# A change to a kernel

A Trainium2 kernel in Tile. Each change is traced through the code before it is run; then its result is given, and at the end why.

## The inputs

From the reference program:

~~~python
D_MODEL = 2048
BATCH = 1
SEQ = 256
DEPTH = 1
MEM_LEN = 256
EPS = 1e-6
DN_HEADS = 8
DN_DK = 128
DN_DV = 128
DN_CONV = 4
DN_CHUNK = 64
SWA_HEADS = 8
SWA_KV_HEADS = 2
SWA_DH = 64
WINDOW = 128
SB_HEADS = 4
SB_DH = 128
SB_BLOCK = 128
X_HEADS = 4
X_DH = 128
D_FF = 4096
FFN_CONV = 3
N_BRANCH = 3
DN_QK_WIDTH = DN_HEADS * DN_DK
DN_WIDTH = DN_HEADS * DN_DV
SWA_WIDTH = SWA_HEADS * SWA_DH
SWA_KV_WIDTH = SWA_KV_HEADS * SWA_DH
SB_WIDTH = SB_HEADS * SB_DH
X_WIDTH = X_HEADS * X_DH
IN_SIZES = (2 * DN_QK_WIDTH + DN_WIDTH, DN_WIDTH, DN_HEADS, DN_HEADS, SWA_WIDTH, 2 * SWA_KV_WIDTH, 3 * SB_WIDTH, N_BRANCH * D_MODEL)
IN_COLS = sum(IN_SIZES)
CHUNK = 64
MIX_WIDTH = D_MODEL
POOL_WIDTH = MIX_WIDTH // 2
POOL_WINDOWS = (2, 4, 8, 16)
POOL_GROUP = POOL_WIDTH // len(POOL_WINDOWS)
HGRN_WIDTH = MIX_WIDTH - POOL_WIDTH
HGRN_HEAD_DIM = 128
HGRN_HEADS = HGRN_WIDTH // HGRN_HEAD_DIM
IN_WIDTH = POOL_WIDTH + 4 * HGRN_WIDTH
D_FF_2 = 4 * D_MODEL
def setup_inputs(seed=0):
    out = dict(first_inputs(seed))
    for name, value in second_inputs(seed + 1).items():
        if name != "x":
            out[name + "_2"] = value
    return out
def setup_inputs(seed=0):
    import zlib
    import numpy as np
    out = dict(_drawn_inputs(seed))
    spreads = {}
    factors = {'dn_norm': 6.478,
     'swa_sinks': 4.309,
     'norm_xattn': 8.0,
     'norm_mem': 8.0,
     'norm_ffn': 3.002,
     'pool_b_2': 4.996}
    for name, (base, spread) in spreads.items():
        noise = np.random.default_rng([zlib.crc32(name.encode()), seed]).standard_normal(out[name].shape)
        drawn = base * np.exp(spread * noise) if base else spread * noise
        out[name] = jnp.asarray(drawn.astype(out[name].dtype))
    for name, factor in factors.items():
        out[name] = (out[name] * factor).astype(out[name].dtype)
    return out
~~~

## The kernel

This version passes the check below. Parts that the changes do not touch are left out, as marked.

~~~python
import math
from contextlib import ExitStack
import numpy as np
import concourse.bass as bass
from concourse import mybir
from concourse._compat import with_exitstack
F32 = mybir.dt.float32
F32R = mybir.dt.float32r
I32 = mybir.dt.int32
U32 = mybir.dt.uint32
AF = mybir.ActivationFunctionType
ALU = mybir.AluOpType
AX = mybir.AxisListType
T = 256
D = 2048
EPS = 1e-6
NEG = -1e30
DLEV = (2, 4, 8, 16, 32, 64)
HLEV = (1, 2, 4, 8, 16, 32, 64)
def _consts():
    p = np.arange(128)[:, None]
    f = np.arange(128)[None, :]
# ... lines 23 to 51 left out
_COFF, _CARR = _consts()
_VECS = [
# ... lines 54 to 59 left out
_VOFF = {}
# ... lines 61 to 64 left out
_VN = _n
@with_exitstack
def tile_kernel(ctx, tc, a, out, dbg=None):
    nc = tc.nc
    V, S, G, PE = nc.vector, nc.scalar, nc.gpsimd, nc.tensor
    PSUM = bass.MemoryType.PSUM
    ctx.enter_context(tc.manual_schedule())
    cp = ctx.enter_context(tc.tile_pool(name="cp", bufs=1))
    wp = ctx.enter_context(tc.tile_pool(name="wp", bufs=3))
    tp = ctx.enter_context(tc.tile_pool(name="tp", bufs=2))
    psg = ctx.enter_context(tc.tile_pool(name="psg", bufs=3, space=PSUM))
    pss = ctx.enter_context(tc.tile_pool(name="pss", bufs=5, space=PSUM))
    cst = [cp.tile([128, _CARR[0].shape[1]], F32, name="cst0"), None, None]
    vec = cp.tile([128, _VN], F32, name="vec")
    def C(k):
        g, o, n = _COFF[k]
        return cst[g][:, o:o + n]
    def W(k):
        o, n = _VOFF[k]
        return vec[:, o:o + n]
    class Operand:
        def __init__(self, *octets):
            self.octets = octets
            self.ok = [False] * (8 * len(octets))
        def __getitem__(self, k):
            if isinstance(k, slice):
                o = k.start // 8
                assert (k.stop - 1) // 8 == o
                return self.octets[o][:, k.start - 8 * o:k.stop - 8 * o]
            return self.octets[k // 8][:, k % 8]
    def octet(pool, name, tag=None):
        return pool.tile([128, 8, 2, T], F32R, name=name, tag=tag or name)
    P0 = (octet(cp, "P0a"), octet(cp, "P0b"))
    P1 = (octet(cp, "P1a"), octet(cp, "P1b"))
    def cs(c):
        return slice(128 * c, 128 * c + 128)
    LOGEXP = "natural_log_exp_and_others"
    cur = [None]
    def table(f):
        t = LOGEXP if f in (AF.Exp, AF.Ln) else f
        if t != cur[0]:
            if t is LOGEXP:
                S.preload_act_table_set(t)
            else:
                S.preload_act_table(f)
            cur[0] = t
    def act(o, i, f, **kw):
        table(f)
        return S.activation(o, i, f, **kw)
    def bc(ap, shape):
        return ap.to_broadcast(shape)
    def dump(name, ap):
        if dbg is not None and name in dbg:
            nc.sync.dma_start(dbg[name], ap)
    active = []
    def spawn(gen, wait=1):
        active.append([gen, wait])
    def slot(n=1):
        for _ in range(n):
            for t in list(active):
                t[1] -= 1
                if t[1] <= 0:
                    try:
                        t[1] = next(t[0]) or 1
                    except StopIteration:
                        active.remove(t)
    class Lane:
        def __init__(self):
            self.todo, self.busy = [], False
        def add(self, gen):
            self.todo.append(gen)
            if not self.busy:
                self.busy = True
                spawn(self.go())
        def go(self):
            while self.todo:
                yield from self.todo.pop(0)
            self.busy = False
    def until(done):
        n = 0
        while not done():
            slot()
            n += 1
            assert n < 5000
    def drain():
        until(lambda: not active)
    order = []
    def plan(name, first, n):
        order.extend((name, first + i) for i in range(n))
# ... lines 154 to 177 left out
    NW = len(order)
    raws, splits = {}, {}
    st = {"load": 0, "split": 0, "next": 0}
    LOOK = 3
    def load():
# ... lines 183 to 185 left out
        r = wp.tile([128, 2, 8, 128], F32, name="wr", tag="wr", bufs=LOOK)
        name, idx = order[i]
        assert order[i + 1] == (name, idx + 1) and idx % 2 == 0
        src = a[name][idx // 2]
# ... lines 190 to 198 left out
    def split_hi():
        i = st["split"]
        if i >= NW:
            return None
        st["split"] += 1
        r = raws.pop(i)
        h = wp.tile([128, 8, 128], F32R, name="wh", tag="wh", bufs=3)
        l = wp.tile([128, 8, 128], F32R, name="wl", tag="wl", bufs=3)
        S.activation(h, r, AF.Copy)
        splits[i] = (h, l)
        return i, r, h, l
    def split_lo(w, half):
        if w is None:
            return
        i, r, h, l = w
        s = slice(4 * half, 4 * half + 4)
        V.tensor_sub(l[:, s], r[:, s], h[:, s].bitcast(F32))
        if half == 1 and i % 2 == 1 and i >= 1:
            load()
    def split_now():
        w = split_hi()
        split_lo(w, 0)
        split_lo(w, 1)
    def mm(o, h, l, A, start, stop):
        both = A.rearrange("p a t -> p (a t)")
        if stop:
            PE.matmul(o[:, T:2 * T], l, A[:, 0], start=False, stop=False)
            PE.matmul(o, h, both, start=False, stop=True)
        else:
            PE.matmul(o, h, both, start=start, stop=False)
            PE.matmul(o[:, T:2 * T], l, A[:, 0], start=False, stop=False)
    banks = {"open": 0}
    def bank(name="pg"):
        until(lambda: banks["open"] < 3)
        banks["open"] += 1
        return psg.tile([128, 2 * T], F32, name=name, tag="g")
    def free(p):
        banks["open"] -= 1
    class Chunk:
        def __init__(self):
            i = st["next"]
            st["next"] += 1
            self.h, self.l = splits.pop(i)
            self.n = 0
            self.w = None
        def block(self, n=1):
            for _ in range(n):
                self.n += 1
                if self.n == 1:
                    self.w = split_hi()
                elif self.n == 5:
                    split_lo(self.w, 0)
                elif self.n == 7:
                    split_lo(self.w, 1)
                slot()
    def wait_for(A, k):
        until(lambda: A.ok[k])
    def gemm(A, nchunk=2, K0=0, o=None, first=True, last=True):
        o = bank() if o is None else o
        for c in range(nchunk):
            w = Chunk()
            for k in range(8):
                kk = K0 + 8 * c + k
                wait_for(A, kk)
                mm(o, w.h[:, k], w.l[:, k], A[kk], first and c == 0 and k == 0,
                   last and c == nchunk - 1 and k == 7)
                w.block()
        return o
    def gemm_two(A):
        ps = [bank(), bank()]
        for c in range(2):
            for o in ps:
                gemm(A, 1, 8 * c, o, c == 0, c == 1)
        return ps
    def gemm_nat(A):
        ps = [bank("pn") for _ in range(2)]
# ... lines 275 to 287 left out
        return ps
    def evac(dst, p, R=None, eng=None):
        S.copy(dst, p[:, T:2 * T])
        yield 3
        V.tensor_add(dst, dst, p[:, 0:T])
        free(p)
        if R is not None:
            while not R.ok:
                yield 1
            (eng or V).tensor_tensor(dst, dst, R.R[0:dst.shape[0]], op=ALU.mult)
        yield 3
    def rsqrt(y, x, t, h):
        V.tensor_scalar(t.bitcast(I32), x.bitcast(I32), 1, None, op0=ALU.logical_shift_right)
        V.tensor_scalar(h, x, -0.5, None, op0=ALU.mult)
        V.tensor_scalar(y.bitcast(I32), t.bitcast(I32), -1.0, float(0x5F3759DF), op0=ALU.mult,
                        op1=ALU.add)
        for _ in range(3):
            V.tensor_mul(t, y, y)
            V.tensor_mul(t, t, h)
            V.scalar_tensor_tensor(y, t, 1.5, y, op0=ALU.add, op1=ALU.mult)
    ones = C("ones")
    ident = C("ident")
    def hi_lo(o):
        return (o[:, 0], o[:, 1]) if len(o.shape) == 3 else (o[:, :, 0], o[:, :, 1])
    def split(A, k, x, g=None):
        oh, ol = hi_lo(A[k])
        if g is None:
            S.activation(oh, x, AF.Copy)
        else:
            S.activation(oh, x, AF.Copy, scale=g)
        yield 2
        if g is None:
            V.tensor_sub(ol, x, oh.bitcast(F32))
        else:
            V.scalar_tensor_tensor(ol, x, g, oh.bitcast(F32), op0=ALU.mult, op1=ALU.subtract)
        for n in range(k.start, k.stop) if isinstance(k, slice) else (k,):
            A.ok[n] = True
    def run(g):
        for _ in g:
            pass
    def col_sums(o, parts):
        for c in range(2):
            for i, p in enumerate(parts):
                PE.matmul(o[:, c:c + 1], p[:, cs(c)], ones[:, 0:1], start=(i == 0),
                          stop=(i == len(parts) - 1))
    class Norm:
        def __init__(self):
            self.R = tp.tile([128, T], F32, name="R", tag="R")
            self.rc = tp.tile([128, 2], F32, name="rc", tag="rc")
            self.ok = False
    def spread(r):
        dg = tp.tile([128, 2, 128], F32, name="dg", tag="dg", bufs=1)
        V.tensor_tensor(dg, bc(ident.unsqueeze(1), [128, 2, 128]),
                        bc(r.unsqueeze(2), [128, 2, 128]), op=ALU.mult)
        return dg
    def spread_mm(dg):
        ps = pss.tile([128, 512], F32, name="pr", tag="s")
        PE.matmul(ps[:, 0:T], ones, dg.rearrange("p a b -> p (a b)"), start=True, stop=True)
        return ps[:, 0:T]
    def rsqrt_tiles():
        return (tp.tile([128, 2], F32, name=n, tag=n) for n in ("nx", "nt", "nh"))
    def norm_gen(N, parts):
        ps = pss.tile([128, 512], F32, name="pr", tag="s")
# ... lines 351 to 357 left out
        ps = spread_mm(dg)
        yield 2
        V.tensor_copy(N.R, ps)
        N.ok = True
    class Squares:
        def __init__(self, n=16):
            self.S = tp.tile([128, 2, T], F32, name="Sq", tag="S")
            self.q, self.n, self.seen = self.S, n, 0
        def add(self, x, scale=1.0):
            i = self.seen
            self.seen += 1
            if i % 2 == 0 and i:
                self.q = tp.tile([128, 2, T], F32, name="q", tag="q")
            S.activation(self.q[:, i % 2], x, AF.Square, scale=scale)
            if i % 2 and 1 < i < self.n - 1:
                q = self.q
                yield 3
                G.tensor_tensor(self.S, self.S, q, op=ALU.add)
        def parts(self):
            assert self.seen == self.n
            return [self.S[:, 0], self.S[:, 1], self.q[:, 0], self.q[:, 1]]
    def after(s, gen):
        while s.seen < s.n:
            yield 1
        yield 14
        yield from gen
# ... lines 384 to 386 left out
    xp = startup.enter_context(tc.tile_pool(name="xp", bufs=1, side="right"))
    xs = [xp.tile([128, 4, T], F32, name=f"x{j}") for j in range(4)]
    abr = xp.tile([128, 256], F32, name="abr")
# ... lines 390 to 400 left out
    abh = xp.tile([128, 256], F32R, name="abh")
    abl = xp.tile([128, 256], F32R, name="abl")
    Ax = Operand(*P0)
# ... lines 404 to 406 left out
    def take_x(j):
        gens = [split(Ax, 4 * j + k, xs[j][:, k], gm[:, 4 * j + k:4 * j + k + 1]) for k in range(4)]
        for n in range(3):
            for g in gens:
                next(g, None)
    def square_x(j):
        gens = [s.add(xs[j][:, 2 * n + m]) for n, s in enumerate((Sx, Sy)) for m in range(2)]
        for g in gens:
            run(g)
    def ab_mm(ks):
        for kk in ks:
            mm(pab[0:16], abh[:, 16 * kk:16 * kk + 16], abl[:, 16 * kk:16 * kk + 16], Ax[kk],
               kk == 0, kk == 15)
# ... lines 420 to 444 left out
    Nx = Norm()
    spawn(norm_gen(Nx, lambda: Sx.parts() + Sy.parts()))
    ac = ExitStack()
    ap_ = ac.enter_context(tc.tile_pool(name="ap", bufs=1))
    def col16(name):
        return ap_.tile([128, 8, 2], F32, name=name)
    cst[1] = ap_.tile([128, _CARR[1].shape[1]], F32, name="cst1")
    nc.scalar.dma_start(cst[1], a["cst1"])
    abT = ap_.tile([16, T], F32, name="abT")
    beta, ngc, eg, neg, kd = (col16(n) for n in ("beta", "ngc", "eg", "neg", "kd"))
    gcT = ap_.tile([16, 128], F32, name="gcT")
    xab, eab, uab, gab = (col16(n) for n in ("xa", "xe", "xu", "xg"))
    ea = ap_.tile([128, 8], F32, name="ea")
    def ab_gen():
        yield from evac(abT, pab[0:16], Nx)
        ps = pss.tile([128, 512], F32, name="pt", tag="s")
# ... lines 461 to 470 left out
        V.tensor_scalar(beta, beta, 1.0, None, op0=ALU.add)
        V.reciprocal(beta, beta)
        yield 3
        V.tensor_scalar(u, e, 1.0, None, op0=ALU.add)
# ... lines 475 to 480 left out
        V.scalar_tensor_tensor(g, xa, 0.0, g, op0=ALU.max, op1=ALU.add)
# ... lines 482 to 485 left out
        ps = pss.tile([128, 512], F32, name="pt", tag="s")
# ... lines 487 to 495 left out
        ps = pss.tile([128, 512], F32, name="pt", tag="s")
# ... lines 497 to 501 left out
    lane0, lane1 = Lane(), Lane()
# ... lines 503 to 505 left out
    wpool = swa_scope.enter_context(tc.tile_pool(name="swa", bufs=1, side="right"))
    SWkv = wpool.tile([128, 2, T], F32, name="SWkv")
    SWq = wpool.tile([128, 4, T], F32, name="SWq")
    vS = wpool.tile([128, 2, 128], F32, name="vS")
# ... lines 510 to 512 left out
    def sw_gen(dst, p):
        yield from evac(dst, p, Nx)
        sw_ok[0] += 1
    def swa_v():
        while sw_ok[0] < 2:
            yield 1
        ps = pss.tile([128, 512], F32, name="pt", tag="s")
        for c in range(2):
            PE.transpose(ps[:, cs(c)], SWkv[:, 1, cs(c)], ident)
        S.copy(vS.rearrange("p a b -> p (a b)"), ps[:, 0:T])
        yield 4
    def swa_gen(j):
        while sw_ok[0] < 3 + j:
            yield 1
        sink = W("swa_sinks")
        hs = (j, j + 4)
        sc = wpool.tile([128, 2, 384], F32, name="sc", tag="sc")
        for x in range(2):
            o = slice(64 * x, 64 * x + 64)
            ps = pss.tile([128, 512], F32, name="psc", tag="s")
# ... lines 533 to 537 left out
        mx, nm, es, sm = (wpool.tile([128, 2, 2], F32, name=n, tag=n) for n in ("mx", "nm", "es", "sm"))
# ... lines 539 to 549 left out
        yield 4
        act(es, es, AF.Exp)
        for x in range(2):
            act(sc[:, x, 0:128], sc[:, x, 0:128], AF.Exp, bias=nm[:, x, 0:1], scale=0.125,
                accum_out=sm[:, x, 0:1])
            act(sc[:, x, 128:384], sc[:, x, 128:384], AF.Exp, bias=nm[:, x, 1:2], scale=0.125,
                accum_out=sm[:, x, 1:2])
            yield 3
        yield 2
# ... lines 559 to 564 left out
        pT = wpool.tile([128, 2, 384], F32, name="pT", tag="pT")
        for x in range(2):
            ps = pss.tile([128, 512], F32, name="pt", tag="s")
            for b in range(3):
                PE.transpose(ps[:, cs(b)], sc[:, x, cs(b)], ident)
            S.copy(pT[:, x], ps[:, 0:384])
            yield 3
        yield 3
        ps = pss.tile([128, 512], F32, name="po", tag="s")
        for x in range(2):
            o = slice(64 * x, 64 * x + 64)
            PE.matmul(ps[o, 0:128], vS[:, 0, o], pT[:, x, 0:128], start=True, stop=True)
            PE.matmul(ps[o, 128:256], vS[:, 0, o], pT[:, x, 128:256], start=True, stop=False)
            PE.matmul(ps[o, 128:256], vS[:, 1, o], pT[:, x, 256:384], start=False, stop=True)
        yield 1
        yield from split(Ay, 8 + j, ps[:, 0:T])
# ... lines 581 to 583 left out
    for t in range(6):
        p = gemm(Ax) if t else p0
        spawn(sw_gen(SWkv[:, t] if t < 2 else SWq[:, t - 2], p))
    dpool = ac.enter_context(tc.tile_pool(name="dn", bufs=1))
    rawp = []
    for i in range(2):
        r = dpool.tile([128, T + 3], F32, name=f"craw{i}")
        G.memset(r[:, 0:3], 0.0)
        rawp.append(r)
    cvw = W("dn_conv").rearrange("p (t w) -> p t w", w=4)
    dkw = 128.0 ** -0.5
    X1 = dpool.tile([128, 4, 128], F32, name="X1")
    G.memset(X1, 0.0)
    onesr = dpool.tile([16, 128], F32R, name="onesr")
    V.tensor_copy(onesr, ones[0:16])
    def grp(name, tag=None):
        return dpool.tile([128, 4, 128], F32, name=name, tag=tag or name)
    def delta_gen(g, QK, ready):
        while not ready[0]:
            yield 1
        us = slice(4 * g, 4 * g + 4)
        def cols(t):
            return t.rearrange("p z c -> p (z c)")[:, us]
        def unit(base, u):
            return QK[:, base + u // 2, cs(u % 2)]
        kn, vn, knT = grp("kn"), grp("vn"), grp("knT")
        junk = dpool.tile([128, 128], F32, name="junk", tag="junk")
        x, r, t, hx = (dpool.tile([128, 8], F32, name=n) for n in (f"lx{g}", f"lr{g}", f"lt{g}", f"lh{g}"))
        def flip(src):
            ps = pss.tile([128, 4, 128], F32, name="pz", tag="s")
            for u in range(4):
                PE.transpose(ps[:, u], src(u), ident)
            return ps
        S.copy(kn, flip(lambda u: unit(0, u)))
        yield 2
        ps = flip(lambda u: unit(2, u))
        for u in range(4):
            S.activation(junk, ps[:, u], AF.Square, accum_out=x[:, 4 + u:5 + u])
        gr = dpool.tile([16, 4, 128], F32, name="gr", tag="LT")
        gh, gl = (dpool.tile([16, 512], F32R, name=n, tag=m) for n, m in (("gh", "qkT"), ("gl", "Z")))
        V.tensor_tensor(gr, bc(gcT.unsqueeze(1), [16, 4, 128]),
                        bc(ident[0:16, us].unsqueeze(2), [16, 4, 128]), op=ALU.mult)
        g2 = gr.rearrange("p a b -> p (a b)")
        V.tensor_copy(gh, g2)
        V.tensor_sub(gl, g2, gh.bitcast(F32))
        yield 3
        S.copy(vn, flip(lambda u: unit(4, u)))
        for u in range(4):
            S.activation(junk, kn[:, u], AF.Square, accum_out=x[:, u:u + 1])
        yield 3
        dT, dm = grp("dT"), grp("dm")
        psd = pss.tile([128, 4, 128], F32, name="pd", tag="s")
        pd2 = psd.rearrange("p a b -> p (a b)")
        PE.matmul(pd2, onesr, gh, start=True, stop=False)
        PE.matmul(pd2, onesr, gl, start=False, stop=True)
        V.tensor_scalar(x, x, EPS, None, op0=ALU.add)
        rsqrt(r, x, t, hx)
        yield 4
        V.tensor_tensor(kn, kn, bc(r[:, 0:4].unsqueeze(2), [128, 4, 128]), op=ALU.mult)
        yield 2
        V.tensor_tensor(dT, psd, bc(cols(ngc).unsqueeze(2), [128, 4, 128]), op=ALU.add)
        V.tensor_scalar(dT, dT, 0.0, None, op0=ALU.min)
        yield 4
        S.copy(knT, flip(lambda u: kn[:, u]))
        act(dT, dT, AF.Exp)
        rq, rqe = (dpool.tile([128, 4], F32, name=n) for n in (f"rq{g}", f"rqe{g}"))
        V.tensor_scalar(rq, r[:, 4:8], dkw, None, op0=ALU.mult)
        V.tensor_mul(rqe, rq, cols(eg))
        G.tensor_tensor(dm, dT, bc(C("triu").unsqueeze(1), [128, 4, 128]), op=ALU.mult)
        yield 8
        LT, qkT = grp("LT"), grp("qkT")
        Xc, Zc = (dpool.tile([128, 4, 32], F32, name=n, tag=n) for n in ("Xc", "Zc"))
        quads = [slice(b, b + 32) for b in range(0, 128, 32)]
        pkk = pss.tile([128, 4, 128], F32, name="pkk", tag="s")
        for u in range(4):
            PE.matmul(pkk[:, u], knT[:, u], knT[:, u], start=True, stop=True)
        for u in range(4):
            V.scalar_tensor_tensor(LT[:, u], pkk[:, u], cols(beta)[:, u:u + 1], dT[:, u],
                                   op0=ALU.mult, op1=ALU.mult)
        for b in quads:
            V.tensor_tensor(Zc[b], LT[b, :, b], bc(C("m1t")[b].unsqueeze(1), [32, 4, 32]), op=ALU.mult)
        V.tensor_tensor(Zc, Zc, bc(C("i32").unsqueeze(1), [128, 4, 32]), op=ALU.add)
        V.transpose(Xc.rearrange("p a b -> p (a b)"), Zc.rearrange("p a b -> p (a b)"))
        yield 6
        pqk = pss.tile([128, 4, 128], F32, name="pqk", tag="s")
        for u in range(4):
            PE.matmul(pqk[:, u], knT[:, u], unit(2, u), start=True, stop=True)
        yield 5
        for h in DLEV[:4]:
            def left(b, u):
                return Xc[b, u].rearrange("p (n two h) -> p n two h", two=2, h=h)[:, :, 0, :]
            Y = dpool.tile([128, 4, 16], F32, name="Y", tag="Y")
            py = pss.tile([128, 4, 16], F32, name="py", tag="s")
            for u in range(4):
                for b in quads:
                    PE.matmul(py[b, u], LT[b, u, b], left(b, u), start=True, stop=True)
            V.tensor_tensor(Y, py, bc(C(f"dl{h}").unsqueeze(1), [128, 4, 16]), op=ALU.mult)
            if h > 2:
                V.transpose(Zc.rearrange("p a b -> p (a b)"), Xc.rearrange("p a b -> p (a b)"))
            else:
                V.tensor_tensor(qkT, pqk, dm, op=ALU.mult)
            yield 4
            py = pss.tile([128, 4, 16], F32, name="py", tag="s")
# ... lines 687 to 693 left out
        py = pss.tile([128, 4, 32], F32, name="py", tag="s")
# ... lines 695 to 698 left out
        Y = dpool.tile([128, 4, 32], F32, name="Y2", tag="Y2")
# ... lines 700 to 704 left out
        py = pss.tile([128, 4, 32], F32, name="py", tag="s")
# ... lines 706 to 711 left out
        Z = grp("Z")
        lo, hi = slice(0, 64), slice(64, 128)
        py = pss.tile([128, 4, 64], F32, name="py", tag="s")
        for u in range(4):
            PE.matmul(py[hi, u], LT[lo, u, hi], X1[lo, u, lo], start=True, stop=True)
        Y = dpool.tile([128, 4, 64], F32, name="Y3", tag="Y3")
        V.tensor_copy(Y[hi], py[hi])
        S.copy(Z, flip(lambda u: X1[:, u]))
        yield 5
        py = pss.tile([128, 4, 64], F32, name="py", tag="s")
# ... lines 722 to 724 left out
        yield 4
        S.copy(Z, flip(lambda u: X1[:, u]))
        kdc, St, vp, oi = (dpool.tile([128, 2, 128], F32, name=n, tag=n) for n in ("kdc", "St", "vp", "oi"))
        vnew, o = grp("vnew", tag="dm"), grp("o", tag="dT")
        for hh in range(2):
            V.tensor_scalar(kdc[:, hh], kn[:, 2 * hh], cols(kd)[:, 2 * hh:2 * hh + 1], None, op0=ALU.mult)
        yield 4
        def solve(c, rhs):
            ps = pss.tile([128, 2, 128], F32, name="pu", tag="s")
            for hh in range(2):
                PE.matmul(ps[:, hh], Z[:, 2 * hh + c], rhs[hh], start=True, stop=True)
            for hh in range(2):
                u = 2 * hh + c
                V.tensor_scalar(vnew[:, u], ps[:, hh], cols(beta)[:, u:u + 1], None, op0=ALU.mult)
        solve(0, [vn[:, 0], vn[:, 2]])
        yield 4
        ps = pss.tile([128, 2, 128], F32, name="pS", tag="s")
        for hh in range(2):
            PE.matmul(ps[:, hh], kdc[:, hh], vnew[:, 2 * hh], start=True, stop=True)
        S.copy(St, ps)
        yield 4
        ps = pss.tile([128, 2, 128], F32, name="pS", tag="s")
        for hh in range(2):
            PE.matmul(ps[:, hh], knT[:, 2 * hh + 1], St[:, hh], start=True, stop=True)
        for hh in range(2):
            u = 2 * hh + 1
            V.scalar_tensor_tensor(vp[:, hh], ps[:, hh], cols(neg)[:, u:u + 1], vn[:, u],
                                   op0=ALU.mult, op1=ALU.add)
        po = pss.tile([128, 2, 128], F32, name="po", tag="s")
        for hh in range(2):
            PE.matmul(po[:, hh], qkT[:, 2 * hh], vnew[:, 2 * hh], start=True, stop=True)
        for hh in range(2):
            S.activation(o[:, 2 * hh], po[:, hh], AF.Copy, scale=rq[:, 2 * hh:2 * hh + 1])
        yield 3
        solve(1, [vp[:, 0], vp[:, 1]])
        po = pss.tile([128, 2, 128], F32, name="po", tag="s")
        for hh in range(2):
            PE.matmul(po[:, hh], unit(2, 2 * hh + 1), St[:, hh], start=True, stop=True)
        for hh in range(2):
            S.activation(oi[:, hh], po[:, hh], AF.Copy, scale=rqe[:, 2 * hh + 1:2 * hh + 2])
        yield 4
        po = pss.tile([128, 2, 128], F32, name="po", tag="s")
        for hh in range(2):
            PE.matmul(po[:, hh], qkT[:, 2 * hh + 1], vnew[:, 2 * hh + 1], start=True, stop=True)
        for hh in range(2):
            u = 2 * hh + 1
            V.scalar_tensor_tensor(o[:, u], po[:, hh], rq[:, u:u + 1], oi[:, hh],
                                   op0=ALU.mult, op1=ALU.add)
        yield 3
        ss = dpool.tile([128, 4], F32, name=f"ss{g}")
        for u in range(4):
            S.activation(knT[:, u], o[:, u], AF.Square, accum_out=ss[:, u:u + 1])
        yield 5
        V.tensor_scalar(x[:, 0:4], ss, 1.0 / 128, EPS, op0=ALU.mult, op1=ALU.add)
        rsqrt(r[:, 0:4], x[:, 0:4], t[:, 0:4], ss)
        V.tensor_tensor(o, o, bc(r[:, 0:4].unsqueeze(2), [128, 4, 128]), op=ALU.mult)
        yield 12
        ps = flip(lambda u: o[:, u])
        yield 1
        y = dpool.tile([128, 2, T], F32, name="y", tag="y")
        V.scalar_tensor_tensor(y.rearrange("p a b -> p (a b)"), ps.rearrange("p a b -> p (a b)"),
                               W("dn_norm"), QK[:, 6:8].rearrange("p a b -> p (a b)"),
                               op0=ALU.mult, op1=ALU.mult)
        yield 3
        yield from split(Ay, slice(2 * g, 2 * g + 2), y)
    def conv_gen(QK, t, p, r, w4):
        yield from evac(r[:, 3:], p, Nx)
        o = QK[:, t]
        S.activation(o, r[:, 3:], AF.Copy, scale=w4[:, 3:4])
        yield 2
        for w in range(3):
            V.scalar_tensor_tensor(o, r[:, w:w + T], w4[:, w:w + 1], o, op0=ALU.mult, op1=ALU.add)
            if w == 1:
                yield 2
    def silu_gen(QK, p, ready):
        yield from evac(QK[:, 7], p, Nx)
        for n in range(2):
            act(QK[:, 4 * n:4 * n + 4], QK[:, 4 * n:4 * n + 4], AF.Silu)
            yield 3
        table(AF.Exp)
        ready[0] = True
    for g in range(4):
        QK = dpool.tile([128, 8, T], F32, name="QK", tag="QK", bufs=2)
        for t in range(6):
            p = gemm(Ax)
            spawn(conv_gen(QK, t, p, rawp[t % 2], cvw[:, 6 * g + t]))
        p = gemm(Ax)
        spawn(evac(QK[:, 6], p, Nx))
        p = gemm(Ax)
        ready = [False]
        spawn(silu_gen(QK, p, ready))
        lane0.add(delta_gen(g, QK, ready))
    until(lambda: not lane1.busy)
    swa_scope.close()
    spool = ac.enter_context(tc.tile_pool(name="sb", bufs=1, side="right"))
    SBk = spool.tile([128, 4, T], F32, name="SBk")
    SBv = spool.tile([128, 4, T], F32, name="SBv")
    SBq = spool.tile([128, 4, T], F32, name="SBq")
    sb_ok = [0]
    def sb_gen(hd):
        while sb_ok[0] <= hd:
            yield 1
        q, k = SBq[:, hd], SBk[:, hd]
        zm = spool.tile([128, 384], F32, name="zm", tag="zm", bufs=2)
        lt = spool.tile([128, 384], F32, name="lt", tag="lt", bufs=2)
        ps = pss.tile([128, 512], F32, name="pz", tag="s")
# ... lines 831 to 834 left out
        yield 3
        S.activation(lt, zm, AF.Abs)
        act(lt, lt, AF.Exp, scale=-1.0)
        act(lt, lt, AF.Ln, bias=1.0)
        yield 7
        V.scalar_tensor_tensor(lt, zm, 0.0, lt, op0=ALU.max, op1=ALU.add)
        yield 4
        ps = pss.tile([128, 512], F32, name="pz", tag="s")
        PE.matmul(ps[:, 0:128], C("tril"), lt[:, 0:128], start=True, stop=True)
        PE.matmul(ps[:, 128:256], C("tril"), lt[:, 128:256], start=True, stop=False)
        PE.matmul(ps[:, 128:256], ones, lt[:, 256:384], start=False, stop=True)
        PE.matmul(ps[:, 256:384], C("tril"), lt[:, 256:384], start=True, stop=True)
        yield 1
        V.tensor_sub(zm, zm, ps[:, 0:384])
        yield 3
        act(zm, zm, AF.Exp)
        yield 5
        ps = pss.tile([128, 512], F32, name="pz", tag="s")
        PE.matmul(ps[:, 0:128], SBv[:, hd, 0:128], zm[:, 0:128], start=True, stop=True)
        PE.matmul(ps[:, 128:256], SBv[:, hd, 0:128], zm[:, 128:256], start=True, stop=False)
        PE.matmul(ps[:, 128:256], SBv[:, hd, 128:256], zm[:, 256:384], start=False, stop=True)
        yield 1
        yield from split(Ay, 12 + hd, ps[:, 0:T])
    def sbv_gen(pn):
        for t in range(2):
            S.activation(SBv[:, :, cs(t)], pn[t].rearrange("p (n c) -> p n c", n=4), AF.Copy,
                         scale=Nx.rc[:, t:t + 1])
            free(pn[t])
            yield 2
    def sbk_gen(hd, p):
        yield from evac(SBk[:, hd], p, Nx)
        sb_ok[0] += 1
    spawn(sbv_gen(gemm_nat(Ax)))
    for hd in range(4):
        spawn(evac(SBq[:, hd], gemm(Ax), Nx))
        spawn(sbk_gen(hd, gemm(Ax)))
        lane1.add(sb_gen(hd))
    mc = ExitStack()
    merged = [0]
    def gate_gen(o, p):
        yield from evac(o, p, Nx)
        act(o, o, AF.Sigmoid)
        yield 2
    def gates(d):
        g3 = tp.tile([128, 3, T], F32, name="g3", tag="g3")
        for b in range(3):
            spawn(gate_gen(g3[:, b], gemm(Ax)))
        return g3
    def branch_gen(d, m, b, p, gate):
        o = M[:, d] if b == 0 else m[:, b - 1]
        yield from evac(o, p)
        G.tensor_tensor(o, o, gate, op=ALU.mult)
        if b == 2:
            yield 4
            G.tensor_tensor(m[:, 0], m[:, 0], m[:, 1], op=ALU.add)
            G.tensor_tensor(M[:, d], M[:, d], m[:, 0], op=ALU.add)
            yield 6
            merged[0] += 1
    def branches(d, g3):
        m = mp.tile([128, 2, T], F32, name="m", tag="m", bufs=2)
        for b, (n0, n1) in enumerate(((0, 8), (8, 12), (12, 16))):
            p = bank()
            if b != 2:
                w = Chunk()
            for k in range(n0, n1):
                mm(p, w.h[:, k % 8], w.l[:, k % 8], Ay[k], k == n0, k == n1 - 1)
                w.block()
            spawn(branch_gen(d, m, b, p, g3[:, b]))
# ... lines 903 to 906 left out
    xc = ctx.enter_context(tc.tile_pool(name="xc", bufs=1))
    X = xc.tile([128, 16, T], F32, name="X")
    nc.scalar.dma_start(X, a["x"])
    MT = mc.enter_context(tc.tile_pool(name="mt", bufs=1)).tile([128, 16, T], F32, name="MT")
    nc.scalar.dma_start(MT, a["mem"])
    mc2 = ExitStack()
    mp = mc2.enter_context(tc.tile_pool(name="mm", bufs=1))
    M = mp.tile([128, 16, T], F32, name="M")
    Sm = Squares()
    Am = Operand(*P0)
    def merged_gen():
        for n in range(16):
            while merged[0] <= n:
                yield 1
            yield from split(Am, n, M[:, n])
# ... lines 922 to 930 left out
    def residual(n, p, gain, A, *sums):
        x = X[:, n]
        V.tensor_add(x, x, p[:, T:2 * T])
        V.tensor_add(x, x, p[:, 0:T])
        free(p)
        yield 3
        yield from split(A, n, x, gain[:, n:n + 1])
        yield 1
        for s, scale in sums:
            yield from s.add(x, scale if isinstance(scale, float) else scale[:, n:n + 1])
# ... lines 941 to 949 left out
    def mem_gen():
        for kk in range(16):
            yield from split(Amem, kk, MT[:, kk], W("norm_mem")[:, kk:kk + 1])
# ... lines 953 to 957 left out
    xpool = xa.enter_context(tc.tile_pool(name="xa", bufs=1, side="right"))
    QT = xpool.tile([128, 4, T], F32, name="QT")
    KT = xpool.tile([128, 4, T], F32, name="KT")
    Vn = xpool.tile([128, 2, 512], F32, name="Vn")
    pTs = [xpool.tile([128, 2, T], F32, name=f"xpT{hd}") for hd in range(4)]
    k_ok, x_ok = [0], [0]
    def kt_gen(i, p):
        yield from evac(KT[:, i], p, Nm)
        k_ok[0] += 1
    xsc = 128.0 ** -0.5
    def xattn_gen(hd):
        while k_ok[0] <= hd:
            yield 1
        ps = pss.tile([128, 2, T], F32, name="px", tag="s")
        for c in range(2):
            PE.matmul(ps[:, c], QT[:, hd, cs(c)], KT[:, hd], start=True, stop=True)
        mx, sm = (xpool.tile([128, 2], F32, name=n, tag=n, bufs=2) for n in ("xmx", "xsm"))
        pr = xpool.tile([128, 2, T], F32, name="xpr", tag="xpr", bufs=2)
        yield 2
        V.tensor_reduce(mx, ps, axis=AX.X, op=ALU.max)
# ... lines 978 to 986 left out
        ps = pss.tile([128, 2, T], F32, name="px", tag="s")
# ... lines 988 to 1004 left out
    def pv_gen(hd):
        ps = pss.tile([128, 512], F32, name="px", tag="s")
        for m in range(2):
            PE.matmul(ps[:, 0:T], Vn[:, m, cs(hd)], pTs[hd][:, m], start=(m == 0), stop=(m == 1))
        yield 1
        yield from split(Axo, hd, ps[:, 0:T])
# ... lines 1011 to 1031 left out
    fp = fc.enter_context(tc.tile_pool(name="ff", bufs=1))
    Aff = Operand(*P0, octet(fp, "P2a"), octet(fp, "P2b"))
    rawf = []
    for i in range(2):
        r = fp.tile([128, 2, T + 2], F32, name=f"fraw{i}")
# ... lines 1037 to 1055 left out
    for c in range(32):
        cv = fp.tile([128, 2, T], F32, name="cv", tag="cv", bufs=3)
# ... lines 1058 to 1061 left out
    gfp = fp.tile([128, 16], F32, name="gfp")
# ... lines 1063 to 1067 left out
    def norm2_gen():
        ps = pss.tile([128, 512], F32, name="pr", tag="s")
# ... lines 1070 to 1073 left out
        y = tp.tile([128, 2], F32, name="ny", tag="ny")
# ... lines 1075 to 1079 left out
        ps = spread_mm(dg)
        V.tensor_mul(x, Nf.rc, Nf.rc)
        V.tensor_tensor(x, x, y, op=ALU.mult)
        V.tensor_scalar(x, x, EPS, None, op0=ALU.add)
# ... lines 1084 to 1088 left out
        ps = spread_mm(dg)
        yield 2
        V.tensor_copy(Np.R, ps)
        Np.ok = True
# ... lines 1093 to 1099 left out
    hp = hc.enter_context(tc.tile_pool(name="hg", bufs=1))
    BH = hp.tile([128, 16, T], F32, name="BH", tag="BH")
    BL, HQ = BH[:, 0:8], BH[:, 8:16]
    HK = hp.tile([128, 8, T], F32, name="HK", tag="HK")
    VG = cp.tile([128, 2, 8, T], F32, name="VG", tag="P0a")
    HV, HG = VG[:, 0], VG[:, 1]
    cst[2] = hp.tile([128, _CARR[2].shape[1]], F32, name="cst2")
    nc.scalar.dma_start(cst[2], a["cst2"])
    lb, ilb, nilb = (hp.tile([128, 8], F32, name=n) for n in ("lb", "ilb", "nilb"))
    lt_ = hp.tile([128, 2, 8], F32, name="lt_")
    lg = W("lb_logits_2").rearrange("p (r t) -> p r t", r=2)
    def lb_gen():
        V.tensor_tensor(lb, lg[:, 0], lg[:, 1], op=ALU.max)
        V.tensor_tensor(lt_, lg, bc(lb.unsqueeze(1), [128, 2, 8]), op=ALU.subtract)
        yield 3
        act(lt_, lt_, AF.Exp)
        yield 6
        V.tensor_add(lb, lt_[:, 0], lt_[:, 1])
        V.reciprocal(lb, lb)
        V.tensor_mul(lb, lb, lt_[:, 0])
        V.tensor_scalar(nilb, lb, -1.0, None, op0=ALU.add)
        V.tensor_scalar(ilb, nilb, -1.0, None, op0=ALU.mult)
        yield 1
# ... lines 1123 to 1141 left out
    def hgrn_gen(g):
# ... lines 1143 to 1146 left out
        AT = hp.tile([128, 4, 128], F32, name="AT", tag="AT", bufs=2)
        A2 = hp.tile([128, 2, 128], F32, name="A2", tag="A2", bufs=2)
        pq = hp.tile([128, 2, T], F32, name="pq", tag="Wt", bufs=4)
        dc = hp.tile([128, 4], F32, name="dc", tag="dc", bufs=2)
        def halves(t, h):
            v = t.rearrange("p a t -> p (a t)").rearrange("p (n two h) -> p n two h", two=2, h=h)
            return v[:, :, 0, :], v[:, :, 1, :]
        def exponents(h):
            Wt = hp.tile([128, 2, T], F32, name="Wt", tag="Wt", bufs=4)
# ... lines 1156 to 1158 left out
                def tot(c):
                    return bc(c4[:, :, c, 63:64].unsqueeze(2), [128, 2, 1, 64])
# ... lines 1161 to 1176 left out
        def factors(Wt, h):
            wL, wR = halves(Wt, h)
            G.tensor_tensor(wL, wL, halves(k, h)[0], op=ALU.mult)
            G.tensor_tensor(wR, wR, halves(q, h)[1], op=ALU.mult)
        def level(W_, h):
            if h == 128:
                ps = pss.tile([128, 2, 128], F32, name="ph", tag="s")
# ... lines 1184 to 1186 left out
            elif h > 16:
                ps = pss.tile([128, 4, 64], F32, name="ph", tag="s")
# ... lines 1189 to 1195 left out
            else:
                ps = pss.tile([128, 4, 64], F32, name="ph", tag="s")
# ... lines 1198 to 1208 left out
        W_ = exponents(levels[0])
# ... lines 1210 to 1213 left out
        ps = pss.tile([128, 512], F32, name="ph", tag="s")
# ... lines 1215 to 1220 left out
        for n, h in enumerate(levels):
# ... lines 1222 to 1231 left out
            if nxt:
                factors(Wn, nxt)
                W_ = Wn
            yield 3
        yield 2
        ps = pss.tile([128, 2, 2, 128], F32, name="ph", tag="s")
# ... lines 1238 to 1245 left out
    YH = []
    def hout_gen(g):
# ... lines 1248 to 1252 left out
        o = hp.tile([128, 2, 256], F32, name="ho", tag="ho", bufs=2)
        V.tensor_tensor(o, HV[:, v2], HG[:, v2], op=ALU.mult)
        j = hp.tile([128, 128], F32, name="hj", tag="hj", bufs=2)
        ss, x, t, h = (hp.tile([128, 4], F32, name=n, tag=n, bufs=2) for n in ("hs", "hx", "ht", "hh"))
# ... lines 1257 to 1264 left out
        V.tensor_tensor(o4, o4, bc(ss.unsqueeze(2), [128, 4, 128]), op=ALU.mult)
        yield 20
        ps = pss.tile([128, 2, 2, 128], F32, name="ph", tag="s")
# ... lines 1268 to 1275 left out
    def bl_gen(i, p, dst, count):
        yield from evac(dst[:, i], p, Np)
        count[0] += 1
    def nat_gen(hf, pn, fn):
        for t in range(2):
            while not Np.ok:
                yield 1
            fn(slice(4 * hf + t, 4 * hf + t + 3, 2), t, pn[t].rearrange("p (n c) -> p n c", n=2))
            free(pn[t])
            yield 2
# ... lines 1286 to 1300 left out
    def hg_fn(d, t, p):
        act(HG[:, d], p, AF.Sigmoid, scale=Np.rc[:, t:t + 1])
        g_ok[0] += 1
# ... lines 1304 to 1308 left out
    u3 = hp.tile([128, 8 * T], F32, name="u3", tag="HK")[:, 0:6 * (T + 16)]
# ... lines 1310 to 1315 left out
    def u_gen(n, j, p):
        S.copy(U[:, j, 16:], p[:, T:2 * T])
        yield 3
        V.tensor_add(U[:, j, 16:], U[:, j, 16:], p[:, 0:T])
        free(p)
        V.tensor_tensor(U[:, j, 16:], U[:, j, 16:], Np.R, op=ALU.mult)
        yield 2
        u_ok[0] += 1
    def window_gen(n, g):
        while u_ok[0] < 2 * n + 2:
            yield 1
        src, w = U, 1
# ... lines 1328 to 1335 left out
        dt = hp.tile([128, 2, T], F32, name="dt", tag="dt", bufs=2)
# ... lines 1337 to 1340 left out
    def pool_gen(g, ps, yp):
        for j in range(2):
            yield from evac(yp[:, j], ps[j])
            kk = 2 * g + j
            V.tensor_scalar(yp[:, j], yp[:, j], W("pool_b_2")[:, kk:kk + 1],
                            W("pool_scale_2")[:, kk:kk + 1], op0=ALU.add, op1=ALU.mult)
            yield 1
        yield from split(YH[0], slice(8 + 2 * g, 10 + 2 * g), yp)
# ... lines 1349 to 1354 left out
    for c in range(2):
        w = Chunk()
        for gi in range(2):
            g = 3 - 2 * c - gi
            yp = hp.tile([128, 2, T], F32, name="yp", tag="yp", bufs=2)
# ... lines 1360 to 1369 left out
    M2 = cp.tile([128, 16, T], F32, name="M2", tag="P0a")
    def post(Sq, then):
        until(lambda: Sq.seen == Sq.n)
        ps = pss.tile([128, 512], F32, name="pr", tag="s")
        col_sums(ps[:, 0:2], Sq.parts())
        x, t, h = rsqrt_tiles()
        N = Norm()
# ... lines 1377 to 1385 left out
    def mix_gen(n, p):
        t = hp.tile([128, T], F32, name="t", tag="t", bufs=3)
        yield from evac(t, p)
        S.activation(M2[:, n], t, AF.Copy, scale=gain5[:, n:n + 1])
        yield from S5.add(t)
# ... lines 1391 to 1418 left out
        live, n = [], 0
# ... lines 1420 to 1431 left out
    ec = ctx.enter_context(tc.tile_pool(name="ec", bufs=1))
# ... lines 1433 to 1438 left out
    def relu_gen(A, n, p):
        t = ec.tile([128, T], F32, name="t", tag="t", bufs=4)
        yield from evac(t, p, N6)
        V.scalar_tensor_tensor(t, t, 0.0, t, op0=ALU.max, op1=ALU.mult)
        yield 2
        yield from split(A, n, t)
# ... lines 1445 to 1457 left out
    for q in range(4):
        A = Operand(*octs[q % 2])
# ... lines 1460 to 1470 left out
    def then_out(v, i, R, Rps):
# ... lines 1472 to 1474 left out
        else:
            V.tensor_tensor(M2[:, v], M2[:, v], Rps, op=ALU.mult)
            if i in (0, 2, 4):
                ps = psg.tile([128, 2, T], F32, name="pf", tag="g")
# ... lines 1479 to 1489 left out
def _tiles(w):
    k, n = w.shape
    w = w.reshape(k // 1024, 8, 128, n // 128, 128).transpose(3, 0, 2, 1, 4)
    return w.reshape(-1, 128, 1024)
def _rows(w):
    return w.reshape(-1, 2, 128, 512).transpose(0, 2, 1, 3).reshape(-1, 128, 1024)
def _feat(x):
    return x.T.reshape(-1, 128, x.shape[0]).transpose(1, 0, 2)
def _vec(v):
    return v.reshape(-1, 128).T
# ... lines 1500 to 1506 left out
    grp = []
# ... lines 1508 to 1559 left out
def kernel(**inputs):
# ... lines 1561 to 1566 left out
    for k, v in arrays.items():
        aps[k[3:-5]] = nc.dram_tensor(k, v.shape, mybir.dt.from_np(v.dtype), kind="ExternalInput").ap()
    out = nc.dram_tensor("out_0_dram", (128, 16, T), F32, kind="ExternalOutput").ap()
# ... lines 1570 to 1575 left out
~~~

## The check

Each version is built for the chip and then run in the instruction-level simulator with its race detector on. The run must end, and the outputs must be finite and agree with the reference within bounds. A version can fail by a data race, a semaphore race, a deadlock, NaN or inf, wrong values, a read of memory that it has not written, or a refusal by the build. The simulator fills memory that was never written with NaN and refuses most reads of bytes that still belong to an earlier tile. Tile gives a tile its slot at its first write; tiles of one tag take their slots in the order in which the code first writes them, while other ready work may be reordered; a deadlock over slots is found when the kernel is built.

## Change 1, to the kernel above

~~~diff
--- before.py
+++ after.py
@@ -598,27 +598,51 @@
     V.tensor_copy(onesr, ones[0:16])
     def grp(name, tag=None):
         return dpool.tile([128, 4, 128], F32, name=name, tag=tag or name)
-    def delta_gen(g, QK, ready):
-        while not ready[0]:
+    def flip(src):
+        ps = pss.tile([128, 4, 128], F32, name="pz", tag="s")
+        for u in range(4):
+            PE.transpose(ps[:, u], src(u), ident)
+        return ps
+    def unit(QK, base, u):
+        return QK[:, base + u // 2, cs(u % 2)]
+    class Delta:
+        def __init__(self, g):
+            self.g, self.ok = g, [False, False]
+            self.QK = dpool.tile([128, 6, T], F32, name="QK", tag="QK", bufs=2)
+            self.z = dpool.tile([128, 2, T], F32, name="z", tag="z", bufs=3)
+            self.r = dpool.tile([128, 8], F32, name=f"lr{g}")
+        def prepare(self):
+            while not self.ok[0]:
+                yield 1
+            yield 4
+            g, QK, r = self.g, self.QK, self.r
+            kn = self.kn = dpool.tile([128, 4, 128], F32, name="kn", tag="kn", bufs=2)
+            junk = dpool.tile([128, 128], F32, name="junk", tag="junk")
+            x, t, hx = (dpool.tile([128, 8], F32, name=n) for n in (f"lx{g}", f"lt{g}", f"lh{g}"))
+            S.copy(kn, flip(lambda u: unit(QK, 0, u)))
+            yield 3
+            ps = flip(lambda u: unit(QK, 2, u))
+            for u in range(4):
+                S.activation(junk, ps[:, u], AF.Square, accum_out=x[:, 4 + u:5 + u])
+            yield 4
+            for u in range(4):
+                S.activation(junk, kn[:, u], AF.Square, accum_out=x[:, u:u + 1])
+            yield 6
+            V.tensor_scalar(x, x, EPS, None, op0=ALU.add)
+            rsqrt(r, x, t, hx)
+            yield 4
+            V.tensor_tensor(kn, kn, bc(r[:, 0:4].unsqueeze(2), [128, 4, 128]), op=ALU.mult)
+            yield 6
+            self.ok[1] = True
+    def delta_gen(d):
+        while not d.ok[1]:
             yield 1
+        g, QK, kn, r = d.g, d.QK, d.kn, d.r
         us = slice(4 * g, 4 * g + 4)
         def cols(t):
             return t.rearrange("p z c -> p (z c)")[:, us]
-        def unit(base, u):
-            return QK[:, base + u // 2, cs(u % 2)]
-        kn, vn, knT = grp("kn"), grp("vn"), grp("knT")
-        junk = dpool.tile([128, 128], F32, name="junk", tag="junk")
-        x, r, t, hx = (dpool.tile([128, 8], F32, name=n) for n in (f"lx{g}", f"lr{g}", f"lt{g}", f"lh{g}"))
-        def flip(src):
-            ps = pss.tile([128, 4, 128], F32, name="pz", tag="s")
-            for u in range(4):
-                PE.transpose(ps[:, u], src(u), ident)
-            return ps
-        S.copy(kn, flip(lambda u: unit(0, u)))
-        yield 2
-        ps = flip(lambda u: unit(2, u))
-        for u in range(4):
-            S.activation(junk, ps[:, u], AF.Square, accum_out=x[:, 4 + u:5 + u])
+        vn, knT = grp("vn"), grp("knT")
+        S.copy(knT, flip(lambda u: kn[:, u]))
         gr = dpool.tile([16, 4, 128], F32, name="gr", tag="LT")
         gh, gl = (dpool.tile([16, 512], F32R, name=n, tag=m) for n, m in (("gh", "qkT"), ("gl", "Z")))
         V.tensor_tensor(gr, bc(gcT.unsqueeze(1), [16, 4, 128]),
@@ -626,31 +650,22 @@
         g2 = gr.rearrange("p a b -> p (a b)")
         V.tensor_copy(gh, g2)
         V.tensor_sub(gl, g2, gh.bitcast(F32))
-        yield 3
-        S.copy(vn, flip(lambda u: unit(4, u)))
-        for u in range(4):
-            S.activation(junk, kn[:, u], AF.Square, accum_out=x[:, u:u + 1])
-        yield 3
+        yield 7
         dT, dm = grp("dT"), grp("dm")
         psd = pss.tile([128, 4, 128], F32, name="pd", tag="s")
         pd2 = psd.rearrange("p a b -> p (a b)")
         PE.matmul(pd2, onesr, gh, start=True, stop=False)
         PE.matmul(pd2, onesr, gl, start=False, stop=True)
-        V.tensor_scalar(x, x, EPS, None, op0=ALU.add)
-        rsqrt(r, x, t, hx)
-        yield 4
-        V.tensor_tensor(kn, kn, bc(r[:, 0:4].unsqueeze(2), [128, 4, 128]), op=ALU.mult)
-        yield 2
         V.tensor_tensor(dT, psd, bc(cols(ngc).unsqueeze(2), [128, 4, 128]), op=ALU.add)
         V.tensor_scalar(dT, dT, 0.0, None, op0=ALU.min)
+        S.copy(vn, flip(lambda u: unit(QK, 4, u)))
         yield 4
-        S.copy(knT, flip(lambda u: kn[:, u]))
         act(dT, dT, AF.Exp)
         rq, rqe = (dpool.tile([128, 4], F32, name=n) for n in (f"rq{g}", f"rqe{g}"))
         V.tensor_scalar(rq, r[:, 4:8], dkw, None, op0=ALU.mult)
         V.tensor_mul(rqe, rq, cols(eg))
         G.tensor_tensor(dm, dT, bc(C("triu").unsqueeze(1), [128, 4, 128]), op=ALU.mult)
-        yield 8
+        yield 3
         LT, qkT = grp("LT"), grp("qkT")
         Xc, Zc = (dpool.tile([128, 4, 32], F32, name=n, tag=n) for n in ("Xc", "Zc"))
         quads = [slice(b, b + 32) for b in range(0, 128, 32)]
@@ -667,7 +682,7 @@
         yield 6
         pqk = pss.tile([128, 4, 128], F32, name="pqk", tag="s")
         for u in range(4):
-            PE.matmul(pqk[:, u], knT[:, u], unit(2, u), start=True, stop=True)
+            PE.matmul(pqk[:, u], knT[:, u], unit(QK, 2, u), start=True, stop=True)
         yield 5
         for h in DLEV[:4]:
             def left(b, u):
@@ -759,7 +774,7 @@
         solve(1, [vp[:, 0], vp[:, 1]])
         po = pss.tile([128, 2, 128], F32, name="po", tag="s")
         for hh in range(2):
-            PE.matmul(po[:, hh], unit(2, 2 * hh + 1), St[:, hh], start=True, stop=True)
+            PE.matmul(po[:, hh], unit(QK, 2, 2 * hh + 1), St[:, hh], start=True, stop=True)
         for hh in range(2):
             S.activation(oi[:, hh], po[:, hh], AF.Copy, scale=rqe[:, 2 * hh + 1:2 * hh + 2])
         yield 4
@@ -771,19 +786,19 @@
             V.scalar_tensor_tensor(o[:, u], po[:, hh], rq[:, u:u + 1], oi[:, hh],
                                    op0=ALU.mult, op1=ALU.add)
         yield 3
-        ss = dpool.tile([128, 4], F32, name=f"ss{g}")
+        ss, x, t = (dpool.tile([128, 4], F32, name=f"{n}{g}") for n in ("ss", "sx", "st"))
         for u in range(4):
             S.activation(knT[:, u], o[:, u], AF.Square, accum_out=ss[:, u:u + 1])
         yield 5
-        V.tensor_scalar(x[:, 0:4], ss, 1.0 / 128, EPS, op0=ALU.mult, op1=ALU.add)
-        rsqrt(r[:, 0:4], x[:, 0:4], t[:, 0:4], ss)
+        V.tensor_scalar(x, ss, 1.0 / 128, EPS, op0=ALU.mult, op1=ALU.add)
+        rsqrt(r[:, 0:4], x, t, ss)
         V.tensor_tensor(o, o, bc(r[:, 0:4].unsqueeze(2), [128, 4, 128]), op=ALU.mult)
         yield 12
         ps = flip(lambda u: o[:, u])
         yield 1
         y = dpool.tile([128, 2, T], F32, name="y", tag="y")
         V.scalar_tensor_tensor(y.rearrange("p a b -> p (a b)"), ps.rearrange("p a b -> p (a b)"),
-                               W("dn_norm"), QK[:, 6:8].rearrange("p a b -> p (a b)"),
+                               W("dn_norm"), d.z.rearrange("p a b -> p (a b)"),
                                op0=ALU.mult, op1=ALU.mult)
         yield 3
         yield from split(Ay, slice(2 * g, 2 * g + 2), y)
@@ -796,24 +811,22 @@
             V.scalar_tensor_tensor(o, r[:, w:w + T], w4[:, w:w + 1], o, op0=ALU.mult, op1=ALU.add)
             if w == 1:
                 yield 2
-    def silu_gen(QK, p, ready):
-        yield from evac(QK[:, 7], p, Nx)
-        for n in range(2):
-            act(QK[:, 4 * n:4 * n + 4], QK[:, 4 * n:4 * n + 4], AF.Silu)
-            yield 3
+    def silu_gen(d, p):
+        yield from evac(d.z[:, 1], p, Nx)
+        for x in (d.QK[:, 0:4], d.QK[:, 4:6], d.z):
+            act(x, x, AF.Silu)
+            yield 2
         table(AF.Exp)
-        ready[0] = True
+        d.ok[0] = True
     for g in range(4):
-        QK = dpool.tile([128, 8, T], F32, name="QK", tag="QK", bufs=2)
+        d = Delta(g)
         for t in range(6):
             p = gemm(Ax)
-            spawn(conv_gen(QK, t, p, rawp[t % 2], cvw[:, 6 * g + t]))
-        p = gemm(Ax)
-        spawn(evac(QK[:, 6], p, Nx))
-        p = gemm(Ax)
-        ready = [False]
-        spawn(silu_gen(QK, p, ready))
-        lane0.add(delta_gen(g, QK, ready))
+            spawn(conv_gen(d.QK, t, p, rawp[t % 2], cvw[:, 6 * g + t]))
+        spawn(evac(d.z[:, 0], gemm(Ax), Nx))
+        spawn(silu_gen(d, gemm(Ax)))
+        spawn(d.prepare())
+        lane0.add(delta_gen(d))
     until(lambda: not lane1.busy)
     swa_scope.close()
     spool = ac.enter_context(tc.tile_pool(name="sb", bufs=1, side="right"))
~~~

### Trace

**Step 1. The hunks in order.**
- Hunk 1: `flip` and `unit` move from `delta_gen` to kernel scope, and `unit` gains `QK`. The new `Delta` holds QK `[128,6,T]` (bufs=2), `z` `[128,2,T]` (bufs=3) and `lr{g}`. Its `prepare` makes `kn` (now bufs=2), `junk`, `lx/lt/lh{g}` and uses transient `pss` banks (tag "s").
- `delta_gen(d)` waits on `d.ok[1]` and then builds `knT` first.
- Hunk 2: the kn norm leaves `delta_gen`, the `vn` flip moves after `dT`, and yields change (7, 4, 3).
- Hunks 3 and 4: `unit(QK, 2, ...)`.
- Hunk 5: the final rsqrt uses new `sx{g}`, `st{g}`, and the gate operand is `d.z`.
- Hunk 6: `silu_gen(d, p)` makes three Silu calls, and the loop spawns `d.prepare()` and adds `delta_gen(d)`.

**Step 2. Does each new name have a writer before its first read?**
`conv_gen(d.QK, t, ...)` writes planes 0..5, and t runs 0..5. `evac(d.z[:, 0], ...)` and `silu_gen`'s `evac(d.z[:, 1], ...)` write both planes of z. `prepare` reads units 0..3 of bases 0 and 2, so planes 0..3. `vn` reads base 4, so planes 4 and 5. The old planes 6 and 7 are read only at the end, now as `d.z`, with the same 512 columns. `r` is written by `rsqrt(r, x, t, hx)`. `x[:, 4:8]` and `x[:, 0:4]` are both filled by `accum_out` before `V.tensor_scalar(x, x, EPS, ...)`. Every column has its writer.

**Step 3. Is Silu applied before the last conv or the z evacuation has been issued?**
The conv for t=5 is spawned two gemms before `silu_gen`. Each gemm has 2 chunks of 8 blocks, so 16 slots, giving 32 slots against yields of about 3+3+2+2. z plane 0 has 16 slots. `silu_gen` itself runs z plane 1's evac through `yield from` first. The calls cover 0:4, 4:6 and z once each; no plane is activated twice. `ok[0]` is set after the last call, and `prepare` polls it. In program order the reads follow the writes, and Tile puts in the semaphores.

**Step 4. Can QK, with two slots, deadlock?**
The schedule is manual, so a write of QK(2) issued before the last read of QK(0) would wait on something later in the same order.
A group takes 8 gemms, 128 slots, so QK(2) is first written near slot 256+16+6. Silu finishes with yields 2+2+2, as long as the old 3+3. Then `prepare` adds 4+3+4+6+4+6 = 27, plus about one slot of polling. `delta_gen` up to LT now yields 7+4+3 = 14, where it was 2+3+3+4+2+4+8 = 26. Everything from LT on therefore comes about 16 slots later for g=0.
The old last read of QK was the gate at the end. The new one is `unit(QK, 2, 2 * hh + 1)` after `solve(1, ...)`, which lies 4+3+5+12+1 = 25 slots before the gate. The net effect is about 9 slots earlier than in a version that builds, whatever the hidden loop yields are. For g=1, `prepare` overlaps the previous delta, so the lane is 12 slots shorter per group. There is more margin than before.

**Step 5. kn with two slots and z with three.**
kn(2) is written by `prepare` of g=2, near slot 384+20. kn(0) is last read at the printed `kdc` scaling in `delta_gen(0)`, which precedes the QK read just placed before about slot 275. kn(3) comes 128 slots later, against delta(1), with the same margin. z(3) is first written near 384+96+16, while z(0) is read at the end of delta(0), around slot 290. No slot is asked for ahead of its release.

**Step 6. One-slot tags now reordered.**
`vn`, `knT`, `dT`, `dm`, `LT`, `qkT` and `Z` are written only inside `delta_gen`, and `Lane.go` finishes one generator before the next. `gr` (tag LT) is read by `gh` and `gl` before LT is written. `gh` (tag qkT) and `gl` (tag Z) are read by the two matmuls into `pd2`, which are issued before qkT and Z are written. `junk` is written only by ScalarE in `prepare`, and its accessors end there. The `o` and `vnew` aliases on `dT` and `dm` are unchanged.

**Step 7. PSUM slots.**
`prepare` now runs beside `delta_gen`, sharing 5 banks of tag "s". Each `flip` in `prepare` is drained in the same step, by `S.copy(kn, ...)` or the four Squares, before a yield, so it holds a bank only transiently. `delta_gen` holds `pqk` across `yield 5`, and `swa_gen` holds `po` across a short yield; part of `swa_gen` is left out. The old `delta_gen` also had transient flips. A held bank needs later readers, and no new one is held across a yield. A transpose into a bank still being read waits until that slot of tag "s" is released.

**Step 8. Arithmetic after the move.**
`kn` is normalised before `self.ok[1] = True`, so `S.copy(knT, flip(...))` takes the normalised kn, as before. `rq` reads `r[:, 4:8]` before the end overwrites `r[:, 0:4]`. In the final `rsqrt(r[:, 0:4], x, t, ss)`, `ss` is read into x before it becomes h. `sx` and `st` are `[128,4]`, matching. The values agree with the old code.

**Step 9. Operand legality.**
GpSimd still gets only SBUF (`dm`, `dT`, a constant). The gate op takes `ps` from PSUM and `d.z` from SBUF, so one PSUM tensor input, which the Trainium skill's PSUM page allows for VectorE. Silu's table is tracked by `cur` at trace time, and `table(AF.Exp)` follows.

**Step 10. Space.**
QK plus z goes from 16 KiB to 12+6 = 18 KiB, kn adds 2 KiB, and the eight small tiles add well under 1 KiB; growth is about 4.3 KiB per partition. The printed large tiles come to about 64 (octets) + 48 (weights) + 17 (`tp`) + 51 (`dn`) + 18 (`sb`) KiB, or 198. `cst0`, `cst1` and `vec` have widths in left-out lines, so the total against about 208 KiB cannot be formed. This stays an open risk, with no printed line showing an overflow.

**Step 11. End of the lane.**
`delta_gen(3)` ends only after `prepare(3)`, so a wait on lane0 or on `Ay.ok` covers both. The close of `ac` is in left-out lines.

**Step 12. Weighing.**
No order, slot or value fault follows from the printed lines. The riskiest new access is the overlapped reuse of QK, and it is closed by the last read moving to `unit(QK, 2, 2 * hh + 1)`, with z taking its own three slots. A build refusal over space is the remaining doubt. The forecast is a pass.

Verdict before the run: it passes the check (chance of passing: 77 in 100).

### Result

The version passed the check.

## Why change 1 passed

A near version deadlocked:

~~~text
DeadlockException: Deadlock detected!
Tile QK_1970 (needed by I-2102, InstActivation from kernel.py::806) is waiting for a slot of tag 'QK' (without tag= or offset=, a tile's tag is its name) of pool 'dn' (bufs=2); all of that tag's slots are held by QK_1228, QK_658.
Tile wr_2152 (needed by I-2153, InstDMACopy from kernel.py::195) is waiting for a slot of tag 'wr' (without tag= or offset=, a tile's tag is its name) of pool 'wp' (bufs=3); all of that tag's slots are held by wr_1878, wr_1955, wr_2055.
If the tiles on a line above must be live at the same time, raise bufs= for their tag or give some of them another tag.
  line 1584, in kernel: with _tile.TileContext(nc) as tc:
~~~

From that version to this one:

~~~diff
--- before.py
+++ after.py
@@ -607,6 +607,8 @@
         return QK[:, base + u // 2, cs(u % 2)]
     class Delta:
-        def __init__(self, g, QK):
-            self.g, self.QK, self.ok = g, QK, [False, False]
+        def __init__(self, g):
+            self.g, self.ok = g, [False, False]
+            self.QK = dpool.tile([128, 6, T], F32, name="QK", tag="QK", bufs=2)
+            self.z = dpool.tile([128, 2, T], F32, name="z", tag="z", bufs=3)
             self.r = dpool.tile([128, 8], F32, name=f"lr{g}")
         def prepare(self):
@@ -797,5 +799,5 @@
         y = dpool.tile([128, 2, T], F32, name="y", tag="y")
         V.scalar_tensor_tensor(y.rearrange("p a b -> p (a b)"), ps.rearrange("p a b -> p (a b)"),
-                               W("dn_norm"), QK[:, 6:8].rearrange("p a b -> p (a b)"),
+                               W("dn_norm"), d.z.rearrange("p a b -> p (a b)"),
                                op0=ALU.mult, op1=ALU.mult)
         yield 3
@@ -810,21 +812,18 @@
             if w == 1:
                 yield 2
-    def silu_gen(QK, p, d):
-        yield from evac(QK[:, 7], p, Nx)
-        for n in range(2):
-            act(QK[:, 4 * n:4 * n + 4], QK[:, 4 * n:4 * n + 4], AF.Silu)
-            yield 3
+    def silu_gen(d, p):
+        yield from evac(d.z[:, 1], p, Nx)
+        for x in (d.QK[:, 0:4], d.QK[:, 4:6], d.z):
+            act(x, x, AF.Silu)
+            yield 2
         table(AF.Exp)
         d.ok[0] = True
     for g in range(4):
-        QK = dpool.tile([128, 8, T], F32, name="QK", tag="QK", bufs=2)
+        d = Delta(g)
         for t in range(6):
             p = gemm(Ax)
-            spawn(conv_gen(QK, t, p, rawp[t % 2], cvw[:, 6 * g + t]))
-        p = gemm(Ax)
-        spawn(evac(QK[:, 6], p, Nx))
-        p = gemm(Ax)
-        d = Delta(g, QK)
-        spawn(silu_gen(QK, p, d))
+            spawn(conv_gen(d.QK, t, p, rawp[t % 2], cvw[:, 6 * g + t]))
+        spawn(evac(d.z[:, 0], gemm(Ax), Nx))
+        spawn(silu_gen(d, gemm(Ax)))
         spawn(d.prepare())
         lane0.add(delta_gen(d))
~~~

The easiest place to break was the two-slot `QK` tag. Moving the norm into `prepare` adds 27 slots of yields and about one of polling. The path to `LT` in `delta_gen` falls from 26 to 14, so everything from there on comes about 16 slots later.

The near version kept `QK` at 8 planes and read `QK[:, 6:8]` in the final gate, so each tile lived to the end of its `delta_gen`. Its message shows the cost: `QK_1970`, the third tile, needed by an activation (likely the first `S.activation(o, r[:, 3:], ...)` of `conv_gen`), finds both slots held by `QK_658` and `QK_1228`. Likely the VectorE calls of `conv_gen` that read that activation's result stand ahead of the first group's gate; the `wr` wait is then likely a consequence.

Here the gate reads `d.z`, a tag with three slots. The last printed read of `QK` becomes `unit(QK, 2, 2 * hh + 1)`, 4+3+5+12+1 = 25 slots before the gate, so about 9 slots earlier than the old kernel's gate. z(3) is first written a group after z(0) is needed.

The deciding rule, that a tile waits at its first write until a slot of its tag is released, comes from the message and the stated checker rule; the slot counts come from the code.

On a chip. No chip run of this version is shown, and a pass in the simulator leaves that open.

The trace in hindsight. The forecast was right. Step 4 decided it: 27 slots in `prepare`, 26 down to 14 in `delta_gen`, 25 before the gate, net 9 earlier; all recount. The near version confirms it, since with the gate still on `QK` the same 16-slot delay deadlocked.



The absolute positions in step 5 ("about slot 275", "around slot 290") are estimates, because some `delta_gen` loop lines are left out. Steps 7 and 11 rest partly on left-out `swa_gen` and closing lines. The result settles the open space total of step 10, the slots for `kn` and `z`, and the PSUM slots, as far as the simulator and build go.

To carry over. When work is moved so that a generator's tail comes later under a manual schedule, recount, for each tag with few slots, the last read of the old tile against the first write of the tile that reuses its slot; a plane read only at the very end can be what keeps the whole tile alive.
